# A change to a kernel

A Trainium2 kernel in Tile. Each change is traced through the code before it is run; then its result is given, and at the end why.

## The inputs

From the reference program:

~~~python
D_MODEL = 1024
BATCH = 1
SEQ = 512
DEPTH = 1
GDN_HEADS = 8
GDN_HEAD_DIM = 128
GDN_WIDTH = GDN_HEADS * GDN_HEAD_DIM
GDN_CHUNK = 64
CONV_K = 5
DIL_GROUPS = ((128, 1), (512, 4), (2048, 16))
DIL_N_GROUPS = 3
DIL_HEADS_PER_GROUP = 4
DIL_HEADS = DIL_N_GROUPS * DIL_HEADS_PER_GROUP
DIL_HEAD_DIM = 128
DIL_WIDTH = DIL_HEADS * DIL_HEAD_DIM
DIL_OUT_WIDTH = DIL_HEADS_PER_GROUP * DIL_HEAD_DIM
DIL_BLOCK = 64
REL_BUCKETS = 32
REL_MAX_DIST = 1024
D_FF = 4 * D_MODEL
EPS = 1e-6
NEG = -1e30
C_QA = 0
C_KA = C_QA + GDN_WIDTH
C_VA = C_KA + GDN_WIDTH
C_ZA = C_VA + GDN_WIDTH
C_AF = C_ZA + GDN_WIDTH
C_AB = C_AF + GDN_HEADS
C_BF = C_AB + GDN_HEADS
C_BB = C_BF + GDN_HEADS
C_QB = C_BB + GDN_HEADS
C_KB = C_QB + DIL_WIDTH
C_VB = C_KB + DIL_WIDTH
C_GA = C_VB + DIL_WIDTH
C_GB = C_GA + D_MODEL
IN_COLS = C_GB + D_MODEL
DEPTH_2 = 2
GRID_W = 64
ROPE_THETA = 10000.0
HEAD_DIM = 64
BLOCK = 128
WINDOW = 128
A_HEADS = 6
A_KV_HEADS = 2
B_HEADS = 6
B_KV_HEADS = 2
C_HEADS = 4
def setup_inputs(seed=0):
    out = dict(first_inputs(seed))
    for name, value in second_inputs(seed + 1).items():
        if name != "x":
            out[name + "_2"] = value
    return out
def setup_inputs(seed=0):
    import zlib
    import numpy as np
    out = dict(_drawn_inputs(seed))
    spreads = {}
    factors = {'norm_g_2': 8.0,
     'a_q_norm_2': 8.0,
     'a_k_norm_2': 8.0,
     'b_sink_2': 8.0,
     'c_q_norm_2': 8.0,
     'c_kv_norm_2': 8.0,
     'final_g_2': 2.668}
    for name, (base, spread) in spreads.items():
        noise = np.random.default_rng([zlib.crc32(name.encode()), seed]).standard_normal(out[name].shape)
        drawn = base * np.exp(spread * noise) if base else spread * noise
        out[name] = __import__('jax').numpy.asarray(drawn.astype(out[name].dtype))
    for name, factor in factors.items():
        out[name] = (out[name] * factor).astype(out[name].dtype)
    return out
~~~

## The kernel

This version passes the check below. Parts that the changes do not touch are left out, as marked.

~~~python
import math
from collections import deque
from contextlib import ExitStack
import numpy as np
import concourse.bass as bass
import concourse.tile as tile
from concourse import mybir
F32 = mybir.dt.float32
F32R = mybir.dt.float32r
F16 = mybir.dt.float16
BF16 = mybir.dt.bfloat16
U16 = mybir.dt.uint16
# ... lines 13 to 17 left out
P = 128
S = 512
D = 1024
NT = 4
KD = 8
GH = 8
NEG = -1e30
EPS = 1e-6
MM_NS, TR_NS = 213, 107
SLOT_NS = 24 * MM_NS
HALF, QF = 512, 0.9
LAG, DIL_LAG = 45, 110
C_END, A_END, O3_AT = 19, 47, 54
BESIDE = (2, 10)
SPLIT_AT = 41
LAYER_PACE = ((1, 1500), (18, 1800), (42, 1700), (47, 3000), (99, 1200))
C_QA, C_KA, C_VA, C_ZA = 0, 1024, 2048, 3072
C_AF = 4096
C_QB = C_AF + 32
C_KB = C_QB + 1536
C_VB = C_KB + 1536
C_GA = C_VB + 1536
C_GB = C_GA + 1024
OUT_KS = (((6, 2), (0, 3)), (3, 1), (4, 2))
# ... lines 42 to 44 left out
NZ = sum(k == "z" for p in FILL for k, _ in p)
ROUNDS = (31,) + (20,) * 7 + (12,)
def stream_plan():
# ... lines 48 to 54 left out
    for kind, i in sum(FILL, []):
# ... lines 56 to 82 left out
    for l in range(2):
# ... lines 84 to 89 left out
        for n in range(4):
            for r0, k in OUT_KS[0]:
                plan.append((f"w_out_2.{l}", r0 * P, k, [(n * 256, 256)]))
        plan.append((f"w_out_2.{l}", OUT_KS[1][0] * P, 1, [(0, D)]))
        for n in range(2):
            plan.append((f"w_out_2.{l}", OUT_KS[2][0] * P, OUT_KS[2][1], [(n * 512, 512)]))
# ... lines 96 to 115 left out
def onehot_lines():
    oh = np.zeros((33, 896), np.float32)
    def put(c0, offs, valid, dist):
        for i, (v, r) in enumerate(zip(valid, dist)):
            if v:
                oh[t5_bucket(np.array([r]))[0], c0 + i] = 1.0
            else:
                oh[32, c0 + i] = 1.0
    o0 = np.arange(384) - 191
    put(0, o0, np.abs(o0) <= 64, o0)
    o1 = np.arange(256) - 127
    put(384, o1, np.abs(o1) <= 64, 4 * o1)
    put(640, o1, o1 % 4 == 0, 4 * o1)
# ... lines 129 to 219 left out
class Net:
    def __init__(self, tc, A):
        self.tc, self.nc, self.A = tc, tc.nc, A
# ... lines 223 to 253 left out
    def split_raw(self, raw, f, k, into=None):
        nc = self.nc
        hi, lo = into or self.parts(self.wp, ("whi", "wlo"), self.WB[1])
# ... lines 257 to 262 left out
    def mm3(self, ps, lh, ll, rh, rl, first, last):
        mm = self.nc.tensor.matmul
        mm(ps, lh, rh, start=first, stop=False)
        mm(ps, lh, rl, start=False, stop=False)
        return mm(ps, ll, rh, start=False, stop=last)
    def proj_a(self, act, k=KD):
        hi, lo = self.slot()
        ps = self.pm.tile([P, S], F32, tag="mm", name="mm", bufs=self.MB)
        ah, al = act
        n = hi.shape[-1]
        for i in range(k):
            self.mm3(ps[:n], hi[:, i], lo[:, i], ah[:, i], al[:, i], i == 0, i == k - 1)
        return ps
    def proj_ah(self, act, banks):
        ah, al = act
        sl = [self.slot() for _ in banks]
        for b in range(2):
            c = slice(256 * b, 256 * b + 256)
            for (hi, lo), ps in zip(sl, banks):
                n = hi.shape[-1]
                for i in range(KD):
                    self.mm3(ps[:n, c], hi[:, i], lo[:, i], ah[:, i, c], al[:, i, c], i == 0, i == KD - 1)
# ... lines 285 to 287 left out
    def proj_t(self, act, take):
        ah, al = act
        sl = [self.slot(self.parts(self.yp, ("whi", "wlo"), 1) if i == 3 else None) for i in range(4)]
        wide = [self.tp.tile([P, KD, S], F32R, tag=f"ff{x}", name=f"w{x}", bufs=1).rearrange("p k n -> p (k n)")
                for x in "hl"]
        sl += [self.slot([w[:, i * D:(i + 1) * D] for w in wide]) for i in range(4)]
        def products(t):
            for t, n in ([(0, 0), (1, 0), (0, 1)], [(1, 1)], [(2, 0), (2, 1)], [(3, 0), (3, 1)])[t]:
                c = slice(t * P, (t + 1) * P)
                ps = self.mmbank()
                for q in range(KD):
                    hi, lo = sl[4 * n + q // 2]
                    yield from self.mm3_g(ps, ah[:, q, c], al[:, q, c], hi[:, q % 2], lo[:, q % 2], q == 0, q == KD - 1)
                take(n, t, ps)
        return products
    def proj_b(self, act, n, kk=2, k=KD, tok=None):
        ah, al = act
        pss = [self.pm.tile([P, S], F32, tag="mm", name="mm", bufs=self.MB) for _ in range(NT)]
        for s in range(k // kk):
            hi, lo = self.slot()
            for t in range(NT):
                for i in range(kk):
                    q = s * kk + i
                    self.mm3(pss[t][:, :n], ah[:, q, t * P:(t + 1) * P], al[:, q, t * P:(t + 1) * P],
                             hi[:, i], lo[:, i], q == 0, q == k - 1)
        return pss
    def proj_b2(self, act, sub=None, blocks=((0, 4), (4, 4))):
# ... lines 315 to 317 left out
        for q0, n in blocks:
            hi, lo = self.slot()
            sl += [(q0 + i, hi[:, i], lo[:, i]) for i in range(n)]
        out = []
        for b in range(2):
            ps = self.pm.tile([P, 2, 256], F32, tag="mm", name="mm", bufs=self.MB)
            for j in range(2):
                t = 2 * b + j
                for i, (q, hi, lo) in enumerate(sl):
                    self.mm3(ps[:, j], sub(ah, q, t), sub(al, q, t), hi, lo, i == 0, i == len(sl) - 1)
            out.append(ps)
        return out
    def rsqrt(self, out, in_, scale, eps=EPS):
# ... lines 331 to 333 left out
        nc.vector.tensor_scalar(t[:, :n], in_, scale, eps, ALU.mult, ALU.add)
        nc.gpsimd.tensor_tensor(out, t[:, :n], self.mhalf[:, :n], ALU.pow)
    def split_evict(self, hi, lo, ps, scale):
        nc = self.nc
        nc.scalar.activation(hi, ps, AF.Copy, scale=scale)
        nc.vector.scalar_tensor_tensor(lo, ps, scale, hi.bitcast(F32), ALU.mult, ALU.subtract)
# ... lines 340 to 342 left out
    def row_rstd(self, x, junk):
        nc, sm = self.nc, self.sm
        ss = sm.tile([P, 2], F32, tag="ssq", name="ssq", bufs=8)
        for i in range(2):
            nc.scalar.activation(junk[i], x[:, i * 512:(i + 1) * 512], AF.Square, accum_out=ss[:, i:i + 1])
        r = sm.tile([P, 1], F32, tag="rstd", name="rstd", bufs=8)
        nc.vector.tensor_tensor(r, ss[:, 0:1], ss[:, 1:2], ALU.add)
        self.rsqrt(r, r, 1.0 / D)
        return r
    def norm_T(self, xs, act, gain, pairs=(0, 1)):
        for p in pairs:
            for _ in self.turn_pair([self.normed(xs[t]) for t in (2 * p, 2 * p + 1)], act, gain, p):
                pass
    def normed(self, x):
        xn = self.big("xn")
        r = self.row_rstd(x, (xn[:, 0:512], xn[:, 512:1024]))
        self.nc.vector.tensor_scalar(xn, x, r, None, ALU.mult)
        return xn
    def turn_pair(self, xn, act, gain, p):
        c = slice(256 * p, 256 * p + 256)
        for k in range(0, KD, 2):
            ps = self.trbank()
            for i in range(2):
                for j in range(2):
                    self.transpose(ps[:, i, j * P:(j + 1) * P], xn[j][:, (k + i) * P:(k + i + 1) * P])
            for i in range(2):
                self.split_evict(act[0][:, k + i, c], act[1][:, k + i, c], ps[:, i], gain[:, k + i:k + i + 1])
            yield
    def norm_last(self, xs, act, gain, products, done, opens):
        xn = []
        for t in range(3):
            for _ in products(t):
                pass
            done(t)
            xn.append(self.normed(xs[t]))
        first = self.turn_pair(xn[:2], act, gain, 0)
        with self.tc.manual_schedule(engines={self.nc.tensor.engine}):
            for i, _ in enumerate(products(3)):
                if i >= BESIDE[0] and (i - BESIDE[0]) % BESIDE[1] == 0:
                    next(first, None)
        done(3)
        opens()
        xn.append(self.normed(xs[3]))
        for _ in self.turn_pair(xn[2:], act, gain, 1):
            pass
    def consts(self):
        nc, A, cp = self.nc, self.A, self.cp
        self.mhalf = cp.tile([P, 16], F32, name="mhalf")
        nc.vector.memset(self.mhalf, -0.5)
# ... lines 392 to 394 left out
        nc.sync.dma_start(cf[:, :P], A["cf"][:, :P])
# ... lines 396 to 398 left out
        nc.sync.dma_start(self.colv, A["colv"])
# ... lines 400 to 402 left out
        nc.sync.dma_start(cf[:, P:], A["cf"][:, P:])
        self.rowv = cp.tile([P, 300], F32, name="rowv")
        nc.sync.dma_start(self.rowv, A["rowv"].to_broadcast([P, 300]))
    def gdn_consts(self):
# ... lines 407 to 409 left out
        nc.sync.dma_start(self.sel, self.A["sel"].rearrange("p (t n) -> p t n", t=8))
        self.cu = gp.tile([P, 10, P], U16, name="cu")
        nc.sync.dma_start(self.cu, self.A["cu"].rearrange("p (l n) -> p l n", l=10))
# ... lines 413 to 428 left out
    def gdn_gates(self):
        nc, sm, gp = self.nc, self.sm, self.gp
        ps = self.gates
# ... lines 432 to 442 left out
        nc.vector.tensor_tensor(xg, pt[:, :, 0:16], bc(self.rowv[:, 0:16]), ALU.add)
        tb = st("tb")
        nc.scalar.activation(tb, pt[:, :, 16:32], AF.Tanh, scale=0.5)
        nc.vector.scalar_tensor_tensor(ab, xg, -1.0, xg, ALU.mult, ALU.max)
        nc.scalar.activation(e, ab, AF.Exp, scale=-1.0)
        nc.vector.tensor_scalar(d, e, 2.0, None, ALU.add)
# ... lines 449 to 452 left out
        for k in (13, 11, 9, 7, 5, 3):
            nc.vector.scalar_tensor_tensor(p, p, 1.0 / k, u, ALU.add, ALU.mult)
        nc.vector.scalar_tensor_tensor(p, p, 1.0, e, ALU.add, ALU.mult)
        nc.vector.tensor_scalar(rl, xg, 0.0, None, ALU.max)
        nc.vector.scalar_tensor_tensor(p, p, 2.0, rl, ALU.mult, ALU.add)
# ... lines 458 to 462 left out
        g, self.beta, self.nbeta = lay("g_dec"), lay("beta"), lay("nbeta")
        for dr in range(2):
            nc.vector.tensor_copy(g[:, dr], p[:, :, dr * GH:(dr + 1) * GH])
            nc.vector.tensor_scalar(self.beta[:, dr], tb[:, :, dr * GH:(dr + 1) * GH], 0.5, 0.5, ALU.mult, ALU.add)
        nc.vector.tensor_scalar(self.nbeta, self.beta, -1.0, None, ALU.mult)
        gh, gl = lay("g_hi", F32R), lay("g_lo", F32R)
# ... lines 469 to 475 stand in the diff
        g2 = g.rearrange("p d t h -> p d (t h)")
        for dr in range(2):
            nc.tensor.matmul(pc[:, 0, dr], self.inclT[dr], g2[:, dr], start=True, stop=True)
            nc.tensor.matmul(pc[:, 1, dr], cf["ls" if dr == 0 else "us"], g2[:, dr], start=True, stop=True)
            nc.tensor.matmul(pc[:, 2, dr], self.ones, g2[:, dr], start=True, stop=True)
# ... lines 481 to 487 left out
    def conv_silu(self, ps, ti, out):
# ... lines 489 to 493 left out
        nc.scalar.activation(acc, ps, AF.Copy, scale=w[:, 2:3])
        for k in (0, 1, 3, 4):
            a, b = max(0, 2 - k), S - max(0, k - 2)
            nc.vector.scalar_tensor_tensor(acc[:, a:b], cp[:, a + k - 2:b + k - 2], w[:, k:k + 1], acc[:, a:b],
                                           ALU.mult, ALU.add)
        nc.scalar.activation(cp, acc, AF.Tanh, scale=0.5)
        nc.vector.scalar_tensor_tensor(out, cp, 1.0, acc, ALU.add, ALU.mult)
    def apsum(self, tag, name, shape=(P, S)):
        return (self.pt if tag == "pt" else self.pa).tile(list(shape), F32, tag=tag, name=name, bufs=self.AB[tag])
    def ipsum(self, name, dt=F32):
        return self.pi.tile([P, NT, P], dt, tag="i", name=name, bufs=2)
    def spsum(self, name, shape=(P, NT, P)):
        return self.ps.tile(list(shape), F32, tag="s", name=name, bufs=2)
    def fpsum(self, name, shape=(P, NT, P), dt=F32):
        return self.pf.tile(list(shape), dt, tag="f", name=name, bufs=2)
    def mm3_g(self, ps, lh, ll, rh, rl, first, last):
        mm = self.nc.tensor.matmul
        t = MM_NS * rh.shape[-1] // S
        mm(ps, lh, rh, start=first, stop=False)
        yield t
        mm(ps, lh, rl, start=False, stop=False)
        yield t
        mm(ps, ll, rh, start=False, stop=last)
        yield t
# ... lines 518 to 522 left out
    def proj_a_g(self, act):
        hi, lo = self.slot()
        self.ahead()
        ps = self.mmbank()
        ah, al = act
        for i in range(KD):
            yield from self.mm3_g(ps, hi[:, i], lo[:, i], ah[:, i], al[:, i], i == 0, i == KD - 1)
        return ps
    def proj_b2_g(self, act, out, sub=None, blocks=((0, 4), (4, 4))):
# ... lines 532 to 534 left out
        for q0, n in blocks:
            hi, lo = self.slot()
            sl += [(q0 + i, hi[:, i], lo[:, i]) for i in range(n)]
        self.ahead()
        self.ahead(False)
        for b in range(2):
            ps = self.pm.tile([P, 2, 256], F32, tag="mm", name="mm", bufs=self.MB)
            for j in range(2):
                t = 2 * b + j
                for i, (q, hi, lo) in enumerate(sl):
                    yield from self.mm3_g(ps[:, j], sub(ah, q, t), sub(al, q, t), hi, lo, i == 0, i == len(sl) - 1)
# ... lines 546 to 550 left out
    def after(self, gen, lag=None):
# ... lines 552 to 556 left out
    def fill_one(self):
        t = 0
        while self.main and not t and self.scans >= self.main[0][0]:
            c = next(self.main[0][1], None)
# ... lines 561 to 578 left out
    def pump(self, ns):
        done = 0
# ... lines 581 to 586 left out
    def drive(self, pace, *chains):
        live = list(chains)
        while live:
            done = 0
            for g in list(live):
                while True:
                    with self.tc.high_priority():
                        r = next(g, None)
                    if r is None:
                        live.remove(g)
                    if r != 0:
                        break
                    done += self.fill_one()
            done += self.pump(pace() - done)
            self.filled += done
    def gdn_proj(self, h):
        nc, tp = self.nc, self.tp
# ... lines 604 to 606 left out
        def done():
            st["left"] -= 1
        def squares(ps, i):
            jk = tp.tile([P, P], F32, tag="jk", name="jk", bufs=1)
# ... lines 611 to 650 left out
        nc, tp = self.nc, self.tp
# ... lines 652 to 673 left out
        nc, tp = self.nc, self.tp
# ... lines 675 to 680 left out
    def gdn_inverse(self, nts, ntls):
        nc, tp = self.nc, self.tp
        D2 = range(2)
        h16 = lambda n, b=4: tp.tile([P, NT, P], F16, tag=n, name=n, bufs=b)
        xs, ys = [h16("x") for _ in D2], [h16("y", 3) for _ in D2]
# ... lines 686 to 785 left out
        nc, tp, sm = self.nc, self.tp, self.sm
# ... lines 787 to 861 left out
        self.main, self.small, self.count, self.scans, self.sts = deque(), deque(), 0, 0, {}
# ... lines 863 to 892 left out
        ps = yield from self.proj_a_g(self.hT)
# ... lines 894 to 896 left out
    def dil_consts(self, dram):
        nc, tp = self.nc, self.tp
        scr = tp.tile([P, 5, S], F32, tag="qkd", name="dscr", bufs=1).rearrange("p a n -> p (a n)")
        relb, oh = scr[0:33, 0:12], scr[0:33, 12:908]
# ... lines 901 to 918 left out
        nc, tp = self.nc, self.tp
# ... lines 920 to 927 left out
    def dil_head(self, hh, part, d):
        nc, tp = self.nc, self.tp
        if part == "a":
            assert len(self.skew) == 4
            k0 = d["k0"] = tp.tile([P, S + P], F32, tag="k0", name="k0", bufs=1)
            nc.gpsimd.memset(k0[:, 0:64], 0.0)
            nc.gpsimd.memset(k0[:, S + 64:S + P], 0.0)
            d["qk"] = tp.tile([P, 5, S], F32, tag="qkd", name="qkd", bufs=1)
        k0, qk = d["k0"], d["qk"]
# ... lines 937 to 960 left out
        nc, tp, sm, cf = self.nc, self.tp, self.sm, self.cf
# ... lines 962 to 995 left out
    def dil_weights(self, hh, ex, stats, v0, v12):
        nc, tp, sm, cf = self.nc, self.tp, self.sm, self.cf
# ... lines 998 to 1012 left out
        for z in range(2):
# ... lines 1014 to 1017 left out
            nc.vector.tensor_tensor(ea, st[:, 0], mx, ALU.subtract)
            nc.vector.tensor_tensor(eb, o[:, 0], mx, ALU.subtract)
# ... lines 1020 to 1023 left out
            nc.vector.tensor_tensor(mx, mx, eb, ALU.add)
# ... lines 1025 to 1029 left out
        for z in (1, 0):
            v = v0 if z == 0 else v12
            pt = tp.tile([P, NT, 2, P], F32, tag="ptd", name="ptd", bufs=1)
            for b in range(2):
                ps = self.fpsum("ptp", (P, 2, 2, P))
                yield from self.transposes_g([(ps[:, j, kb], ex[z][:, 2 * b + j, kb * P:(kb + 1) * P])
# ... lines 1036 to 1048 left out
            else:
                nc.vector.tensor_tensor(o12, po.rearrange("p t n -> p (t n)"), o12, ALU.add)
                nc.sync.dma_start(self.obT[hh], o12)
    def rms_add(self, y, x, post, junk):
        nc = self.nc
        r = self.row_rstd(y, (junk[:, 0:512], junk[:, 512:1024]))
        for i, eng in enumerate((nc.gpsimd, nc.vector)):
            c = slice(i * 512, (i + 1) * 512)
            nc.vector.scalar_tensor_tensor(y[:, c], y[:, c], r, post[:, c], ALU.mult, ALU.mult)
            eng.tensor_tensor(x[:, c], x[:, c], y[:, c], ALU.add)
    def big(self, name):
        return self.np.tile([P, D], F32, tag="p4", name=name, bufs=self.NB)
    def merge(self, mg):
        nc, tp = self.nc, self.tp
        acts = []
        for n, src in ((GH, self.oaT), (4, self.obT)):
            hi, lo = (tp.tile([P, n, S], F32R, name=f"o{n}_{x}") for x in "hl")
            for i in range(n):
# ... lines 1067 to 1074 left out
                nc.vector.tensor_tensor(lo[:, i], r, hi[:, i].bitcast(F32), ALU.subtract)
            acts.append((hi, lo))
        for d in range(KD):
            ts_ = []
            for _ in range(2):
                ps = self.proj_a(self.hT)
                g = tp.tile([P, S], F32, tag="gate", name="gate", bufs=6)
                nc.scalar.activation(g, ps, AF.Tanh, scale=0.5)
                ts_.append(g)
            for i, k in enumerate((GH, 4)):
                ps = self.proj_a(acts[i], k)
                nc.vector.scalar_tensor_tensor(ts_[i], ts_[i], 1.0, ps, ALU.add, ALU.mult)
            nc.gpsimd.tensor_tensor(ts_[0], ts_[0], ts_[1], ALU.add)
            nc.scalar.activation(mg[0][:, d], ts_[0], AF.Copy, scale=0.5)
            nc.vector.scalar_tensor_tensor(mg[1][:, d], ts_[0], 0.5, mg[0][:, d].bitcast(F32), ALU.mult, ALU.subtract)
    def post_row(self, i, pool, tag="post", bufs=1):
        t = pool.tile([P, D], F32, tag=tag, name="post", bufs=bufs)
        self.nc.sync.dma_start(t, self.A["post"][i:i + 1].to_broadcast([P, D]))
        return t
    def rows4(self, name, pool):
        return [pool.tile([P, D], F32, tag="y", name=name, bufs=NT) for _ in range(NT)]
    def norm_tiles(self, name):
        return tuple(self.np.tile([P, KD, S], F32R, tag="h16", name=f"{name}_{x}", bufs=2) for x in "hl")
    def add_norm(self, ys, xs, post, pool, gain, products, opens):
        junk = [pool.tile([P, D], BF16, tag="junk", name="junk", bufs=1) for _ in range(4)]
        h = self.norm_tiles("hn")
        self.norm_last(xs, h, gain, products, lambda t: self.rms_add(ys[t], xs[t], post, junk[t]), opens)
        return h
    def ff_group(self, h2, g, pool, f):
        nc = self.nc
        ah, al = (pool.tile([P, KD, S], F32R, tag=f"ff{x}", name=f"ff{x}", bufs=1) for x in "hl")
        pss = self.proj_ah(h2, [self.mmbank() for _ in range(3)]) if g == 0 else []
        for j in range(8):
            ps = pss[j] if j < len(pss) else self.proj_a(h2)
            r = self.tp.tile([P, S], F32, tag="t2", name="relu", bufs=self.TB)
            nc.scalar.activation(r, ps, AF.Relu)
            nc.gpsimd.tensor_tensor(r, r, r, ALU.mult)
            nc.scalar.copy(ah[:, j], r)
            nc.vector.tensor_tensor(al[:, j], r, ah[:, j].bitcast(F32), ALU.subtract)
        def take(n, t, ps):
# ... lines 1115 to 1117 left out
            else:
                nc.vector.tensor_tensor(o, ps, o, ALU.add)
# ... lines 1120 to 1124 left out
    def layer_consts(self):
        nc, tp = self.nc, self.tp
# ... lines 1127 to 1129 left out
        nc.sync.dma_start(self.rope, self.A["rope"].rearrange("p (t n) -> p t n", t=NT))
        wm = tp.tile([P, S], F32, tag="e", name="wm", bufs=3)[:, 0:3 * P]
        nc.sync.dma_start(wm, self.A["wmask"])
# ... lines 1133 to 1160 left out
    def silu2(self, out, ps, shape=None):
        nc = self.nc
        nc.scalar.activation(out, ps, AF.Tanh, scale=0.5)
        nc.vector.scalar_tensor_tensor(out, out, 1.0, ps, ALU.add, ALU.mult)
    def store_v(self, vt, t, ps, scale=1.0):
        nc = self.nc
        nc.scalar.activation(vt[:, t, :, 0:64], ps, AF.Copy, scale=scale)
        nc.vector.scalar_tensor_tensor(vt[:, t, :, 64:128], ps, scale, vt[:, t, :, 0:64].bitcast(F32),
                                       ALU.mult, ALU.subtract)
    def qpair(self, src, scale):
        nc = self.nc
        ps = self.apsum("pt", "qp")
# ... lines 1173 to 1175 left out
        for b in range(2):
            q = self.tp.tile([P, S], F32R, tag="qk", name="q_op", bufs=self.QB)
            a, c = slice(64 * b, 64 * b + 64), slice(64 - 64 * b, 128 - 64 * b)
            nc.scalar.activation(q[a], ps[a], AF.Copy, scale=scale)
            nc.vector.scalar_tensor_tensor(q[c], ps[a], scale, q[a].bitcast(F32), ALU.mult, ALU.subtract)
            out.append(q)
        return out
    def ksplit(self, src, rows=P):
        nc = self.nc
        ps = self.apsum("pt", "kp")
        for t in range(NT):
            self.transpose(ps[:rows, t * P:(t + 1) * P], src(t))
        hi, lo = (self.tp.tile([P, S], F32R, tag="qk", name="k_op", bufs=self.QB) for _ in range(2))
        nc.scalar.copy(hi[:rows], ps[:rows])
        nc.vector.tensor_tensor(lo[:rows], ps[:rows], hi[:rows].bitcast(F32), ALU.subtract)
        return hi, lo
    def attend(self, scores, blocks, v, sink=None):
        nc, tp, sm = self.nc, self.tp, self.sm
        den = sm.tile([P, NT], F32, tag="den", name="den", bufs=4)
        po, parts = [], {}
        def exps(t):
            k0, k1 = blocks[t]
            w = (k1 - k0) * P
# ... lines 1199 to 1210 left out
        def turn(t):
            b, j = divmod(t, 2)
            kb0, kb1 = rng(b)
            if j == 0:
                parts["p"] = [self.np.tile([P, NT, 256], F32R, tag="p4", name="pT", bufs=self.NB) for _ in range(2)]
            ph, pl = parts["p"]
            e = parts.pop(t)
            k0, k1 = blocks[t]
            n, o0 = k1 - k0, k0 - kb0
# ... lines 1220 to 1222 left out
            oh, ol = (a[:, o0:o0 + n, j * P:(j + 1) * P] for a in (ph, pl))
            nc.scalar.copy(oh, pt[:, :n])
            nc.vector.tensor_tensor(ol, pt[:, :n], oh.bitcast(F32), ALU.subtract)
            for i in list(range(0, o0)) + list(range(o0 + n, kb1 - kb0)):
# ... lines 1227 to 1243 left out
    def heads(self, jobs, also):
# ... lines 1245 to 1260 left out
        for s in range(n + 2):
# ... lines 1262 to 1279 left out
            self.scans += 1
            yield 1
    def head_out(self, o, b, po, den, gate):
        nc = self.nc
        a, c = slice(64 * b, 64 * b + 64), slice(64 - 64 * b, 128 - 64 * b)
        nc.scalar.copy(o[a], po[c])
        nc.vector.tensor_tensor(o[a], po[a], o[a], ALU.add)
# ... lines 1287 to 1295 left out
        return self.tp.tile([P, S], F32, tag="o32", name="o32", bufs=5)
    def latents(self, l, h):
        nc, tp, sm = self.nc, self.tp, self.sm
        gq = self.colv[:, 33 + 3 * l:36 + 3 * l]
        cT = []
        krT = tp.tile([P, S], F32, tag="e", name="krT", bufs=3)
        banks = [self.mmbank(), self.mmbank(), self.apsum("ps", "mm3")]
        for i, (w, ps) in enumerate(zip((P, 64, P), self.proj_ah(h, banks))):
            hi, lo = (tp.tile([P, S], F32R, tag="qk", name="c_op", bufs=self.QB) for _ in range(2))
            self.split_evict(hi[:w], lo[:w], ps[:w], gq[:w, i:i + 1])
            sq = tp.tile([P, S], F32, tag="e", name="csq", bufs=3)
            nc.scalar.activation(sq[:w], ps[:w], AF.Square)
            if i == 1:
# ... lines 1309 to 1315 stand in the diff
        wc = self.A["wc"][:, 1280 * l:1280 * (l + 1)]
        def qk_proj(st, rope_c, rope_s, norm):
            qt = st["qt"] = tp.tile([P, NT, 640], F32, tag="qt", name="qt", bufs=2)
            sq = None
            if norm:
                sq = st["sq"] = sm.tile([P, 2, NT, 4], F32, tag="sq", name="sq", bufs=2)
            def out(hf, b, ps):
                tb = slice(2 * b, 2 * b + 2)
                z, u = (tp.tile([P, 2, 4, 64], F32, tag=n, name=n, bufs=b) for n, b in (("zt", 2), ("zu", 1)))
                p4 = ps.rearrange("p t (h n) -> p t h n", h=4)
                if norm:
                    v = lambda a: a[:, hf, tb].rearrange("p t h -> p (t h)")
                    nc.scalar.activation(u, p4, AF.Square)
                    nc.vector.tensor_reduce(sq[:, hf, tb], u, axis=AX.X, op=ALU.add)
# ... lines 1330 to 1333 left out
                for h0, n, kind in groups:
                    hs = slice(h0, h0 + n)
# ... lines 1336 to 1346 left out
                nc.gpsimd.tensor_tensor(qd, z[:, :, 0:m], u[:, :, 0:m], ALU.add)
# ... lines 1348 to 1352 left out
                for j in range(2):
                    kd = qt[:, 2 * b + j, 384:640].rearrange("p (h d n) -> p h d n", h=2, d=2)
                    kz, ku = (a[:, j, 2:4, None, :].to_broadcast([P, 2, 2, 64]) for a in (z, u))
                    nc.gpsimd.tensor_tensor(kd, kz, ku, ALU.add)
# ... lines 1357 to 1359 left out
            for hf in range(2):
                yield from self.proj_b2_g(h, lambda b, ps: out(hf, b, ps))
        def v_proj(st):
# ... lines 1363 to 1368 left out
            yield from self.proj_b2_g(h, out)
        def g_proj(st):
            yield from self.proj_b2_g(h, lambda b, ps: self.silu2(st["g"][:, 2 * b:2 * b + 2, 128:384], ps))
        gc = tp.tile([P, NT, 384], F32, tag="gt", name="gc", bufs=2)
        def c_gate():
            yield from self.proj_b2_g(h, lambda b, ps: self.silu2(gc[:, 2 * b:2 * b + 2, 0:256], ps))
        def w_out(n):
            def out(b, ps):
                x = xr[:, 2 * b:2 * b + 2, n * 256:(n + 1) * 256]
                nc.vector.tensor_tensor(x, ps, x, ALU.add)
            yield from self.proj_b2_g((oh, ol), out, blocks=OUT_KS[0])
        def w_out_row(k):
            hi, lo = self.slot()
            for t in range(NT):
                c = slice(t * P, (t + 1) * P)
                for n in range(2):
                    m = slice(n * 512, (n + 1) * 512)
                    ps = self.mmbank()
                    yield from self.mm3_g(ps, oh[:, k, c], ol[:, k, c], hi[:, 0, m], lo[:, 0, m], True, True)
                    x = xr[:, t, m]
                    nc.vector.tensor_tensor(x, ps, x, ALU.add)
# ... lines 1390 to 1397 stand in the diff
                (1, v_proj(sa)), (1, g_proj(sa)), (C_END, qk_proj(sb, (bco, bco), (bsi, bsi), False)),
                (C_END, v_proj(sb)), (C_END, g_proj(sb))] + [(A_END, w_out(n)) for n in range(4)] + [(O3_AT, w_out_row(3))]
        self.main, self.small, self.count, self.scans = deque(main), deque(), 0, 0
        wq, wk = (self.split_weights(w, k, self.parts4())
                  for w, k in ((wc[:, 0:768], 2), (wc[:, 768:1280], 1)))
        yield 1
# ... lines 1404 to 1406 left out
        for t in range(NT):
            nc.tensor.transpose(pk[:, t], krT[64:96, t * P:(t + 1) * P], self.ident[64:96, 64:96])
        krt = sm.tile([P, NT, 32], F32, tag="krt", name="krt", bufs=1)
        nc.scalar.copy(krt, pk)
        for t in range(NT):
            c = slice(t * P, (t + 1) * P)
            for i in range(3):
                sq, w = cT[i][3], cT[i][2]
                nc.tensor.matmul(cs[:, t, i // 2:i // 2 + 1], sq[:w, c], self.ones1[:w], start=i != 1, stop=i > 0)
                for _ in range(3):
# ... lines 1417 to 1423 left out
        vc = [tp.tile([P, NT, 2, 128], F32R, tag="v", name="vc", bufs=3) for _ in range(2)]
        mcos, msin = rc[:, :, 256:288], rc[:, :, 288:320]
        for t in range(NT):
# ... lines 1427 to 1429 left out
            nc.vector.tensor_tensor(kc[:, t, :, 64:96], tt[:, 0:1].to_broadcast([P, 4, 32]),
                                    uu[:, 0:1].to_broadcast([P, 4, 32]), ALU.add)
        while self.main[0][0] == 0:
            yield 1
        for t in range(NT):
            ps = self.apsum("ps", "uq")
            for i in range(2):
                hi, lo, w, _ = cT[i]
                c = slice(t * P, (t + 1) * P)
                self.mm3(ps[:, :384], hi[:w, c], lo[:w, c], wq[0][:w, i], wq[1][:w, i], i == 0, i == 1)
            q4 = qc[:, t]
            nc.scalar.activation(q4, ps[:, :384].rearrange("p (h n) -> p h n", h=4), AF.Copy, scale=rs[:, t, 0:1])
            tt, uu = (sm.tile([P, 4, 32], F32, tag=n, name=n, bufs=2) for n in ("rt", "ru"))
            self.rope_apply(q4[:, :, 64:96], 4, 32, mcos[:, t], msin[:, t], tt, uu)
            nc.vector.tensor_tensor(q4[:, :, 64:96], tt, uu, ALU.add)
        for t in range(NT):
            ps = self.apsum("pt" if t < 2 else "ps", "ukv")
            hi, lo = cT[2][:2]
            c = slice(t * P, (t + 1) * P)
            self.mm3(ps, hi[:, c], lo[:, c], wk[0][:, 0], wk[1][:, 0], True, True)
            p4 = ps.rearrange("p (h n) -> p h n", h=4)
            nc.scalar.activation(kc[:, t, :, 0:64], p4[:, :, 0:64], AF.Copy, scale=rs[:, t, 1:2])
            for i in range(2):
                self.store_v(vc[i], t, p4[:, 2 * i:2 * i + 2, 64:128], rs[:, t, 1:2])
        self.scans = 1
# ... lines 1455 to 1462 left out
        def c_job(hd):
            pi, b = divmod(hd, 2)
            g = lambda: gc[:, :, pi * P:(pi + 1) * P]
            qk = []
            def ops(a):
                if b == 0 and a is qc:
                    o[6 + pi] = self.o_pair()
                qk.append(self.ksplit(lambda t: a[:, t, hd], 96))
            def head():
                (qh, ql), (kh, kl) = qk
                def scores(ps, t, k0, k1):
                    c = slice(t * P, (t + 1) * P)
                    self.mm3(ps, qh[:96, c], ql[:96, c], kh[:96, k0:k1], kl[:96, k0:k1], True, True)
                return self.attend(scores, full, lambda kb: vc[pi][:, kb, b])
            end = lambda po, den: self.head_out(o[6 + pi], b, po, den, g()[:, :, 64 * b:64 * b + 64])
            return {0: lambda: ops(qc), 3: lambda: ops(kc)}, head, end, pair_end(6 + pi, g) if b else None
        def gqa_jobs(o0, st, blocks, sinks=False, mask=None):
# ... lines 1480 to 1482 left out
            def job(hd):
                pi, b = divmod(hd, 2)
                g = lambda: st["g"][:, :, pi * P:(pi + 1) * P]
                def ops():
                    qs[pi] = self.qpair(lambda t: st["qt"][:, t, P * pi:P * (pi + 1)], 0.125)
                    o[o0 + pi] = self.o_pair()
                def head():
                    q, (kh, kl) = qs[pi][b], kk[hd // 3]
                    def scores(ps, t, k0, k1):
                        c = slice(t * P, (t + 1) * P)
                        if mask is not None:
                            m0 = P + k0 - t * P
                            nc.tensor.matmul(ps, self.ident_r, mask[:, m0:m0 + k1 - k0], start=True, stop=False)
                        nc.tensor.matmul(ps, q[:, c], kh[:, k0:k1], start=mask is None, stop=False)
                        nc.tensor.matmul(ps, q[:, c], kl[:, k0:k1], start=False, stop=True)
                    return self.attend(scores, blocks, lambda kb: st["v"][:, kb, hd // 3],
                                       sk[:, hd:hd + 1] if sinks else None)
                end = lambda po, den: self.head_out(o[o0 + pi], b, po, den, g()[:, :, 64 * b:64 * b + 64])
                pre = {1: ops} if b == 0 else {}
                if hd in (0, 3):
                    pre[3] = lambda: keys(hd // 3)
                return pre, head, end, pair_end(o0 + pi, g) if b else None
            return [job(hd) for hd in range(6)]
# ... lines 1506 to 1527 stand in the diff
        psum = lambda n, b: tc.tile_pool(name=n, bufs=b, space=PSUM, reuse_waits="tile")
        with (
            ExitStack() as outer,
            pool("cp") as self.cp, pool("wp") as self.wp, pool("sm") as self.sm,
            tc.tile_pool(name="dram", bufs=1, space=DRAM) as dram,
        ):
# ... lines 1534 to 1536 left out
            xrow = lambda t: self.A["x"][t * P:(t + 1) * P]
# ... lines 1538 to 1543 left out
            ):
                self.NB, self.MB = 4, 2
                self.trbank = lambda: self.fpsum("tr", (P, 2, 256))
                with pool("bp") as self.np:
                    xs = [self.np.tile([P, D], F32, name=f"x{t}") for t in range(NT)]
                    for t in range(2):
                        nc.sync.dma_start(xs[t], xrow(t))
                    consts = self.consts()
                    next(consts)
                    for t in range(2, NT):
                        nc.sync.dma_start(xs[t], xrow(t))
                    next(consts, None)
                    self.norm_T(xs, self.hT, self.colv[:, 0:8], (0,))
                    for _ in range(2):
                        self.split_ahead()
                    self.norm_T(xs, self.hT, self.colv[:, 0:8], (1,))
# ... lines 1560 to 1569 left out
            mg = tuple(mgp.tile([P, KD, S], F32R, tag=f"ff{x}", name=f"mg_{x}") for x in "hl")
            xr = xrp.tile([P, NT, D], F32, name="xr")
            xs = [xr[:, t] for t in range(NT)]
# ... lines 1573 to 1580 left out
            for t in range(NT):
                nc.sync.dma_start(xs[t], xrow(t))
            post = self.post_row(0, yp)
            ys = self.rows4("y", yp)
            def take(n, t, ps):
                nc.scalar.copy(ys[t][:, n * 512:(n + 1) * 512], ps)
            h2 = self.add_norm(ys, xs, post, yp, self.colv[:, 8:16], self.proj_t(mg, take), lambda: None)
            post = self.post_row(1, yp)
            f = self.rows4("f", yp)
            for g in range(4):
                last = self.ff_group(h2, g, (self.tp, mgp)[g % 2], f)
            def opens():
# ... lines 1593 to 1595 left out
                self.pm, self.pa, self.pt = (lay.enter_context(psum(n, b)) for n, b in (("pm3", 2), ("pa", 4), ("pt", 2)))
                self.trbank = lambda: self.apsum("pt", "tr", (P, 2, 256))
            gains = [self.colv[:, 16 + 8 * l:24 + 8 * l] for l in range(2)]
            h = self.add_norm(f, xs, post, yp, gains[0], last, opens)
            right.close()
            self.QB = 8
# ... lines 1602 to 1624 stand in the diff
def kernel(**inputs):
    import concourse.bacc as bacc
    from concourse.bass_utils import run_bass_kernel_spmd
    nc = bacc.Bacc("TRN2", target_bir_lowering=False, num_devices=1)
    arrays = prep(inputs)
    A = {n: nc.dram_tensor(n, a.shape, mybir.dt.from_np(a.dtype), kind="ExternalInput").ap()
         for n, a in arrays.items()}
    A["out"] = nc.dram_tensor("out", (S, D), F32, kind="ExternalOutput").ap()
    with tile.TileContext(nc) as tc:
        build(tc, A)
    r = run_bass_kernel_spmd(nc, [arrays], core_ids=[0])
    return r.results[0]["out"][None]
~~~

## The check

Each version is built for the chip and then run in the instruction-level simulator with its race detector on. The run must end, and the outputs must be finite and agree with the reference within bounds. A version can fail by a data race, a semaphore race, a deadlock, NaN or inf, wrong values, a read of memory that it has not written, or a refusal by the build. The simulator fills memory that was never written with NaN and refuses most reads of bytes that still belong to an earlier tile. Tile gives a tile its slot at its first write; tiles of one tag take their slots in the order in which the code first writes them, while other ready work may be reordered; a deadlock over slots is found when the kernel is built. The race detector takes semaphore waits and drains, with what follows from them, as order. Queue order serves between TensorE's matmuls and transposes, except in the row-tile case below; on another engine it does not order a compute instruction's write after an earlier compute instruction's read, whatever the distance. It also counts as data races, when nothing orders them, two engines on one PSUM bank and 32-partition quadrant, reads included; two matmuls from different row tiles of one tiling mode into one bank and quadrant; and two Pool instructions in which different Q7 cores both read or both write the same 16 partitions, the cores being counted from each operand's start partition. A wait on an engine's compute instruction covers its earlier compute instructions. Most reads of SBUF or PSUM bytes last written under another tensor's name are refused, padding included.

## Change 1, to the kernel above

~~~diff
--- before.py
+++ after.py
@@ -469,7 +469,7 @@
         nc.vector.tensor_copy(gh, g)
         nc.vector.tensor_tensor(gl, g, gh.bitcast(F32), ALU.subtract)
         self.gsplit = (gh, gl)
-        for _ in range(4):
+        for _ in range(5):
             yield 1
         pc = self.spsum("pc_g", (P, 3, 2, NT * GH))
         cf = self.cf
@@ -1309,7 +1309,7 @@
                 nc.scalar.copy(krT[64:96], ps[64:96])
             cT.append((hi, lo, w, sq))
         return cT, krT
-    def layer(self, l, xr, h, oo, cT, krT):
+    def layer(self, l, xr, h, oo, last, cT, krT):
         nc, tp, sm = self.nc, self.tp, self.sm
         tabs = self.rope_tables(l)
         rc = self.rope
@@ -1390,8 +1390,12 @@
         oh, ol = oo
         o = [None] * KD
         def split_o(i):
-            nc.scalar.activation(oh[:, i], o[i], AF.Copy, scale=0.5)
-            nc.vector.scalar_tensor_tensor(ol[:, i], o[i], 0.5, oh[:, i].bitcast(F32), ALU.mult, ALU.subtract)
+            if i in last:
+                hi, lo = last[i] = [tp.tile([P, S], F32R, tag="qk", name="o_op", bufs=self.QB) for _ in range(2)]
+            else:
+                hi, lo = oh[:, i], ol[:, i]
+            nc.scalar.activation(hi, o[i], AF.Copy, scale=0.5)
+            nc.vector.scalar_tensor_tensor(lo, o[i], 0.5, hi.bitcast(F32), ALU.mult, ALU.subtract)
         bco, bsi = rc[:, :, 128:192], rc[:, :, 192:256]
         sa, sb = {}, {}
         main = [(0, c_gate()), (1, qk_proj(sa, (tabs[0][0], tabs[1][0]), (tabs[0][1], tabs[1][1]), True)),
@@ -1506,22 +1510,44 @@
         sk = self.nsink
         jobs = [c_job(hd) for hd in range(4)] + gqa_jobs(0, sa, full) + gqa_jobs(3, sb, near, True, self.wmask)
         yield from self.heads(jobs, {SPLIT_AT + i: lambda k=k: split_o(k) for i, k in enumerate((6, 7, 0, 1, 2))})
-    def layer_end(self, xr, oh, ol):
-        nc = self.nc
+    def layer_end(self, xr, last):
         sl = [self.slot() for _ in range(2)]
-        k0, kn = OUT_KS[2]
-        for t0 in (0, 2):
-            pss = {}
-            for i in range(kn):
-                for t in (t0, t0 + 1):
+        ks = list(last)
+        pss = {}
+        def products(t):
+            for k, ts in ((0, (0, 1)), (1, (0,))) if t == 0 else ((1, (1,)),) if t == 1 else ((0, (t,)), (1, (t,))):
+                oh, ol = last[ks[k]]
+                for t in ts:
                     c = slice(t * P, (t + 1) * P)
                     for n, (hi, lo) in enumerate(sl):
-                        if i == 0:
+                        if k == 0:
                             pss[t, n] = self.mmbank() if t % 2 == 0 else self.apsum("ps", "mm4")
-                        self.mm3(pss[t, n], oh[:, k0 + i, c], ol[:, k0 + i, c], hi[:, i], lo[:, i], i == 0, i == kn - 1)
-                        if i == kn - 1:
+                        ps = pss[t, n]
+                        yield from self.mm3_g(ps, oh[:, c], ol[:, c], hi[:, k], lo[:, k], k == 0, k == 1)
+                        if k == 1:
                             x = xr[:, t, n * 512:(n + 1) * 512]
-                            nc.vector.tensor_tensor(x, pss[t, n], x, ALU.add)
+                            self.nc.vector.tensor_tensor(x, ps, x, ALU.add)
+        return products
+    def out_tile(self, t, x, post):
+        nc = self.nc
+        half = lambda a: [a[:, i * 512:(i + 1) * 512] for i in range(2)]
+        out = self.A["out"][t * P:(t + 1) * P]
+        jk = [self.tp.tile([P, S], F32, tag="e", name="junk", bufs=3) for _ in range(2)]
+        if t < NT - 1:
+            r = self.row_rstd(x, jk)
+            for x_, p_ in zip(half(x), half(post)):
+                nc.vector.scalar_tensor_tensor(x_, x_, r, p_, ALU.mult, ALU.mult)
+            nc.sync.dma_start(out, x)
+            return
+        xp = self.big("xn")
+        for eng, y, x_, p_ in zip((nc.gpsimd, nc.vector), half(xp), half(x), half(post)):
+            eng.tensor_tensor(y, x_, p_, ALU.mult)
+        r = self.row_rstd(x, jk)
+        (y0, y1), (o0, o1) = half(xp), half(out)
+        nc.vector.tensor_scalar(y1, y1, r, None, ALU.mult)
+        nc.sync.dma_start(o1, y1)
+        nc.scalar.activation(y0, y0, AF.Copy, scale=r)
+        nc.sync.dma_start(o0, y0)
     def run(self):
         tc, nc = self.tc, self.nc
         pool = lambda n: tc.tile_pool(name=n, bufs=1, reuse_waits="tile")
@@ -1602,23 +1628,22 @@
             self.tp = lay.enter_context(pool("tp4"))
             self.layer_consts()
             for l in range(2):
-                if l:
-                    h = self.norm_tiles("hl")
-                    self.norm_T(xs, h, gains[l])
                 oo = self.norm_tiles("ol")
                 lat = self.latents(l, h)
+                last = dict.fromkeys(range(OUT_KS[2][0], sum(OUT_KS[2])))
                 with tc.manual_schedule(engines={nc.tensor.engine}):
-                    self.drive(lambda: next(q for end, q in LAYER_PACE if self.scans < end), self.layer(l, xr, h, oo, *lat))
+                    self.drive(lambda: next(q for end, q in LAYER_PACE if self.scans < end),
+                               self.layer(l, xr, h, oo, last, *lat))
                     self.pump(math.inf)
-                self.layer_end(xr, *oo)
+                products = self.layer_end(xr, last)
+                if l == 0:
+                    h = self.norm_tiles("hl")
+                    self.norm_last(xs, h, gains[1], products, lambda t: None, lambda: None)
             post = self.post_row(2, self.np, "p4", self.NB)
             for t in range(NT):
-                jk = [self.tp.tile([P, S], F32, tag="e", name="junk", bufs=3) for _ in range(2)]
-                r = self.row_rstd(xs[t], jk)
-                for i in range(2):
-                    c = slice(i * 512, (i + 1) * 512)
-                    nc.vector.scalar_tensor_tensor(xs[t][:, c], xs[t][:, c], r, post[:, c], ALU.mult, ALU.mult)
-                nc.sync.dma_start(self.A["out"][t * P:(t + 1) * P], xs[t])
+                for _ in products(t):
+                    pass
+                self.out_tile(t, xs[t], post)
             lay.close()
 def build(tc, A):
     Net(tc, A).run()
~~~

### Trace

1. Hunks in order.
   - `gdn_gates`: four `yield 1` become five before `self.spsum("pc_g", ...)`, tag `s`.
   - `layer` gains the argument `last`.
   - `split_o(i)`: if `i in last`, it writes two new `[P, S]` F32R tiles of tag `qk`; otherwise it writes `oh[:, i]`, `ol[:, i]` of tag `h16`.
   - `layer_end` becomes a generator factory `products(t)`, with PSUM tags `mm` and `ps`, adding into `xr`.
   - `out_tile` is new: tags `e` and `p4`, and output DMAs.
   - `run`: layer 1's `norm_T` is replaced by `self.norm_last(xs, h, gains[1], products, ...)` after layer 0. The tail calls `products(t)` and then `out_tile`.

2. `gdn_gates`. `drive` treats a yielded 1 as a turn, so the bank `pc_g` is requested one turn later. The operand `g` is written earlier in the same chain. The other `s` users and the start of the scans are in left-out lines, so the spacing against them cannot be counted. No printed line depends on the number 4.

3. `last` keys. `OUT_KS[2]` is `(4, 2)`, so `range(4, sum((4, 2)))` is 4, 5. `w_out` reads rows 6, 7, 0, 1, 2 and `w_out_row(3)` reads row 3 from `oh`, `ol`; neither reads 4 or 5. `ks = [4, 5]`. The entries are replaced by lists in `split_o`; replacing a value leaves key order alone. The calls of `split_o` for 3, 4 and 5 are in left-out lines; the printed dictionary covers 6, 7, 0, 1, 2.

4. Can the `qk` tag run out with `QB = 8`? Near the end, pair 4 uses heads 2 and 3 of the second GQA set, and pair 5 uses heads 4 and 5. Once pair 4 ends, key set 0 (heads 0 to 2) has no reader. What stays live is key set 1 (2 tiles), the q tiles of pair 5 (2) and `last[4]` (2), which is 6. `last[5]` makes 8. No cycle appears. In layer 1, `latents` asks for six `c_op` tiles, after layer 0's products have been issued in full, so `last` of layer 0 has its last reader before them.

5. `products` as matmul groups.
   - `t=0`: k=0 for tiles 0 and 1, then k=1 for tile 0.
   - `t=1`: k=1 for tile 1.
   - `t=2` and `t=3`: both k for that tile.

   Each `(t, n)` gets its own bank at k=0 and `start` is `k == 0`. Two `mm` banks serve the even tile and two `ps` banks the odd tile. Since each group has a bank to itself, the `first_mm` clear described in the Trainium skill's PSUM page cannot touch another open group. The bank of `(0, n)` is read by the VectorE add before `(2, n)` asks for an `mm` slot. Weight shapes: the plan's last entry per layer is two strips of k=2, 512 columns, matching `hi[:, k]` for k in 0, 1 with a 512-column output. These close.

6. Are all adds issued? The add for k=1 follows the third yield of `mm3_g`, so it is traced on the next request. `for _ in products(t): pass` and the `enumerate` loop both run to exhaustion, so every add is issued before `normed(xs[t])`.

7. `norm_last` with this generator. Its transposes of pair 0 come only from
   `if i >= BESIDE[0] and (i - BESIDE[0]) % BESIDE[1] == 0: next(first, None)`, with `BESIDE = (2, 10)`. How many advances does `first` need, and how many does it get?
   - `turn_pair` loops `for k in range(0, KD, 2)`: k = 0, 2, 4, 6, one yield each. Each turn writes rows k and k+1 of `act`, columns `c = slice(0, 256)` for p=0. Four advances are needed.
   - With `proj_t`, `products(3)` runs (3,0) and (3,1), each 8 q times 3 yields, which is 48. Indices 2, 12, 22, 32, 42 qualify: five advances, enough.
   - With the new `products(3)`: k=0 has n = 0, 1 at 3 yields each (i = 0 to 5), and k=1 has the same (i = 6 to 11). That is 12 yields, i from 0 to 11. i=2 qualifies; the next candidate is 12, which never occurs. There is one advance.

8. Is `first` drained later? After the loop the lines are `done(3)`, `opens()`, `xn.append(self.normed(xs[3]))`, then `for _ in self.turn_pair(xn[2:], act, gain, 1)`. That last loop is a new generator for p=1 and columns 256 to 511. `done` and `opens` are `lambda t: None` and `lambda: None`. Nothing advances `first` again. For `hl_h` and `hl_l`, rows 0 and 1 get all 512 columns, while rows 2 to 7 get columns 256 to 511 only. Columns 0 to 255 of rows 2 to 7 are not written.

9. Who reads them? Layer 1 calls `self.latents(1, h)`, whose `proj_ah` starts with b=0, `c = slice(0, 256)`, and runs `for i in range(KD)` over `ah[:, i, c]`, `al[:, i, c]`. At i=2 the matmul reads bytes that `hl` never wrote. Does an earlier write under that name supply them? `h` is a fresh `norm_tiles("hl")`, tag `h16`, `bufs=2`. Both slots were last used by `ol` (rows 0, 1, 2, 3, 6, 7 split there) and before that by `hn`. At row 2 the bytes hold `ol` data, under another tensor's name. The read is refused. No scheduling freedom supplies the missing instructions, because they are never traced.

10. Can a build failure come first? The `hl` slots need the readers of `ol` gone: `w_out` and `w_out_row(3)` end in `self.pump(math.inf)`, and the new `products` reads `last` rather than `oh`, so no cycle arises there. `xn` takes up to four `p4` tiles. The value of `NB` in this phase is in left-out lines, but the first two lose their last reader at the single advance (i=2), which precedes the transposes of pair 1. The products' banks are `mm` and `ps`; the transposes use tag `pt`. No cycle is printed.

11. `out_tile`. For `t < 3` it scales in place and stores, as the removed code did. For `t = 3`, Pool multiplies SBUF operands and writes `xp[:, 0:512]`, while VectorE writes the other half. The two halves are then scaled by `r` on ScalarE and VectorE and stored to `o0` and `o1`. Operands are legal: no PSUM operand on Pool, and `r` is `[P, 1]`. `post` and `xp` are both `p4`, with few others live. This closes, and it lies after the fault anyway.

12. Weighing. The `gdn_gates` shift and the `qk` retention show no failure in the printed lines. The interleave in `norm_last` is certain: 12 yields give one advance where four are needed, leaving six of eight rows of the first 256 columns of the new `hl` tiles unwritten. The first event forecast is the refused read in layer 1's `proj_ah`, at i=2, rather than wrong values at the output.

Verdict before the run: it reads memory that it has not written, or goes out of bounds (chance of passing: 3 in 100).

### Result

The version read memory that it had not written, or went out of bounds.

~~~text
RuntimeError: Attempt to read data for sbuf tensor hl_h_15799 (id: 1977) accessed memory that's potentially conflicting with
  - ol_h_12248 (line 1097, 
~~~

## Trying a fix

Steps 7 to 9 found it: hl_h_15799 is the under-filled tile, and ol_h_12248, to which line 1097 belongs before the message is cut, the slot's earlier tenant. The three missing turns of `first` must be issued before layer 1's `latents` reads `hl`; here they go before `normed(xs[3])`.

~~~diff
--- before.py
+++ after.py
@@ -381,4 +381,6 @@
                 if i >= BESIDE[0] and (i - BESIDE[0]) % BESIDE[1] == 0:
                     next(first, None)
+            for _ in first:
+                pass
         done(3)
         opens()
~~~

The drain issues k = 2, 4 and 6 after the one advance at i = 2, so all eight rows get columns 0 to 255. With `proj_t` the generator is already exhausted, and nothing changes there. The transposes take `pt` banks one after another, each freed by its evictions, while the products use `mm` and `ps`. The remaining risk is a fault that the refused read hid in layer 1 or `out_tile`; the printed lines show none. Chance of passing: 88 in 100.

The patched version passed the check.

The run confirms that draining `first` completes the `hl` tiles, and that the build and the rest of the change pass together; the patched version was not run on a chip. The patch cures the fault. Three of the four turns now follow all 12 yields of `products(3)` instead of standing between them. By count, an interval of 3 for this call would advance at i = 2, 5, 8 and 11, which is four turns; that was not run. No hunk was tested alone, and `NB` of that phase was left out.

## Why change 1 failed

The rule, from the message and the check: most reads of SBUF or PSUM bytes last written under another tensor's name are refused, this matmul's read of `hl` among them. Before the change layer 1's `norm_T` ran `turn_pair` to its end for both pairs, and the only caller of `norm_last`, `add_norm`, got products long enough where it was given `proj_t(mg, take)`; the products of its second call are returned in left-out lines of `ff_group`. By the code a chip would be harmed too: the missing writes are never issued, and layer 1 would use stale activations.

The trace in hindsight. The trace's forecast was right, and steps 7 to 9 decided it. Two steps leaned on unprinted values: step 5's "two `ps` banks the odd tile" needs `self.AB`, and step 11's "few others live" needs `NB` of that phase. The patched version's pass shows that the build finds no slot deadlock, and settles the `pc_g` delay, the `qk` retention and `out_tile` together for the simulator.

To carry over. When a generator is advanced from inside another's loop and the outer one is replaced by a shorter one, count the advances against the yields needed, and look for a line that drains the rest before its output is read.
